# A change to a kernel

A Trainium2 kernel in Tile. Each change is traced through the code before it is run; then its result is given, and at the end why.

## The inputs

From the reference program:

~~~python
D_MODEL = 1024
BATCH = 1
SEQ = 512
DEPTH = 1
HG_HEADS = 4
HG_DK = 128
HG_DV = 128
HG_WIDTH = HG_HEADS * HG_DV
HG_CHUNK = 16
NSA_HEADS = 8
NSA_KV_HEADS = 2
NSA_HEAD_DIM = 64
NSA_WIDTH = NSA_HEADS * NSA_HEAD_DIM
KV_WIDTH = NSA_KV_HEADS * NSA_HEAD_DIM
CMP_BLOCK = 32
CMP_STRIDE = 16
CMP_HIDDEN = 256
SLC_BLOCK = 64
SLC_TOPK = 16
SLC_Q_BLOCK = 64
WINDOW = 512
Q_BLOCK = 128
ROPE_THETA = 500000.0
ROPE_DIM = NSA_HEAD_DIM // 4
D_FF = 2816
CONV_WIDTH = 3
EPS = 1e-6
MIX_WIDTH = HG_WIDTH + NSA_WIDTH
PROJ_SPLITS = (HG_WIDTH, HG_WIDTH, HG_WIDTH, HG_WIDTH, NSA_WIDTH, KV_WIDTH, KV_WIDTH, KV_WIDTH, KV_WIDTH, KV_WIDTH, KV_WIDTH, 3 * NSA_HEADS)
PROJ_WIDTH = sum(PROJ_SPLITS)
NEG_INF = -1e30
FORCE_SCORE = 1e4
kernel_name = 'hymba_hgrn2_nsa_convffn'
F32 = jnp.float32
_drawn_inputs = setup_inputs
def setup_inputs(seed: int = 0) -> dict:
    key = jax.random.key(seed)
    ks = jax.random.split(key, 24)
    def nrm(k, shape, scale):
        return jax.random.normal(k, shape, F32) * scale
    cmp_in = CMP_BLOCK * NSA_HEAD_DIM
    return {
        'x': nrm(ks[0], (BATCH, SEQ, D_MODEL), 1.0),
        'positions': jax.random.randint(ks[1], (BATCH, 1), 0, 1024, dtype=jnp.int32) + jnp.arange(SEQ, dtype=jnp.int32)[None, :],
        'ln1_gain': 1.0 + nrm(ks[2], (DEPTH, D_MODEL), 0.02),
        'w_in': nrm(ks[3], (DEPTH, D_MODEL, PROJ_WIDTH), D_MODEL ** -0.5),
        'hgrn_lb_param': nrm(ks[4], (DEPTH + 1, HG_WIDTH), 0.1),
        'hgrn_out_gain': 1.0 + nrm(ks[5], (DEPTH, HG_WIDTH), 0.02),
        'cmp_pe_k': nrm(ks[6], (DEPTH, CMP_BLOCK, NSA_HEAD_DIM), 0.1),
        'cmp_pe_v': nrm(ks[7], (DEPTH, CMP_BLOCK, NSA_HEAD_DIM), 0.1),
        'cmp_k_w1': nrm(ks[8], (DEPTH, cmp_in, CMP_HIDDEN), cmp_in ** -0.5),
        'cmp_k_w2': nrm(ks[9], (DEPTH, CMP_HIDDEN, NSA_HEAD_DIM), CMP_HIDDEN ** -0.5),
        'cmp_v_w1': nrm(ks[10], (DEPTH, cmp_in, CMP_HIDDEN), cmp_in ** -0.5),
        'cmp_v_w2': nrm(ks[11], (DEPTH, CMP_HIDDEN, NSA_HEAD_DIM), CMP_HIDDEN ** -0.5),
        'nsa_out_gain': 1.0 + nrm(ks[12], (DEPTH, NSA_WIDTH), 0.02),
        'w_o': nrm(ks[13], (DEPTH, MIX_WIDTH, D_MODEL), MIX_WIDTH ** -0.5),
        'ln2_gain': 1.0 + nrm(ks[14], (DEPTH, D_MODEL), 0.02),
        'ffn_w_gate': nrm(ks[15], (DEPTH, D_MODEL, D_FF), D_MODEL ** -0.5),
        'ffn_w_up': nrm(ks[16], (DEPTH, D_MODEL, D_FF), D_MODEL ** -0.5),
        'ffn_conv_w': nrm(ks[17], (DEPTH, CONV_WIDTH, D_FF), CONV_WIDTH ** -0.5),
        'ffn_conv_b': nrm(ks[18], (DEPTH, D_FF), 0.02),
        'ffn_w_down': nrm(ks[19], (DEPTH, D_FF, D_MODEL), D_FF ** -0.5),
        'final_gain': 1.0 + nrm(ks[20], (D_MODEL,), 0.02),
    }
def setup_inputs(seed=0):
    import zlib
    import numpy as np
    out = dict(_drawn_inputs(seed))
    spreads = {}
    factors = {'hgrn_out_gain': 7.792,
     'cmp_pe_k': 5.924,
     'nsa_out_gain': 4.891,
     'ln2_gain': 4.68,
     'ffn_conv_b': 6.711,
     'final_gain': 2.968}
    for name, (base, spread) in spreads.items():
        noise = np.random.default_rng([zlib.crc32(name.encode()), seed]).standard_normal(out[name].shape)
        drawn = base * np.exp(spread * noise) if base else spread * noise
        out[name] = __import__('jax').numpy.asarray(drawn.astype(out[name].dtype))
    for name, factor in factors.items():
        out[name] = (out[name] * factor).astype(out[name].dtype)
    return out
~~~

## The kernel

This version passes the check below. Parts that the changes do not touch are left out, as marked.

~~~python
from contextlib import ExitStack
import concourse.bass as bass
import concourse.tile as tile
from concourse import mybir
from concourse._compat import with_exitstack
F32 = mybir.dt.float32
F32R = mybir.dt.float32r
BF16 = mybir.dt.bfloat16
I32 = mybir.dt.int32
AF = mybir.ActivationFunctionType
ALU = mybir.AluOpType
AX = mybir.AxisListType
PSUM = bass.MemoryType.PSUM
P = 128
SEQ = 512
DM = 1024
KT = DM // P
NT = SEQ // P
D_FF = 2816
FB = D_FF // P
HD = 64
NB = 4
NCMP = 31
EPS = 1e-6
WSLOT = 1120
OFF_HQ, OFF_HF, OFF_HI, OFF_HG = 0, 512, 1024, 1536
OFF_NQ, OFF_KC, OFF_VC, OFF_KS, OFF_VS, OFF_KW, OFF_VW = 2048, 2560, 2688, 2816, 2944, 3072, 3200
C_ID, C_TRI, C_RST, C_II, C_INV, C_VAL, C_KEEP = 0, 128, 256, 768, 832, 833, 834
C_CAUS, C_CMP, C_END = 834, 962, 1474
@with_exitstack
def kernel_body(ctx: ExitStack, tc: tile.TileContext, ins, consts: bass.AP, out: bass.AP, dbg=None):
# ... lines 32 to 34 left out
    w_in = ins["w_in"][0].rearrange("(k p) c -> p k c", p=P)
# ... lines 36 to 39 left out
    cp = ctx.enter_context(tc.tile_pool(name="cp", bufs=1))
    wp = ctx.enter_context(tc.tile_pool(name="wp", bufs=4))
    sm = ctx.enter_context(tc.tile_pool(name="sm", bufs=4))
    def mm(o, lhsT, rhs, start, stop):
        nc.tensor.matmul(o, lhsT, rhs, start=start, stop=stop, skip_group_check=True)
    cst = cp.tile([P, C_KEEP], F32, name="cst")
    ident = cst[:, C_ID:C_ID + P]
    tri = cst[:, C_TRI:C_TRI + P].bitcast(I32)
    rst = cst[:, C_RST:C_RST + SEQ]
    ii = cst[:, C_II:C_II + HD]
    identb = cp.tile([P, P], BF16, name="identb")
    causb = cp.tile([P, P], BF16, name="causb")
    cmpb = cp.tile([P, NT * P], BF16, name="cmpb")
    mhalf = cp.tile([P, 12], F32, name="mhalf")
    nc.gpsimd.memset(mhalf, -0.5)
    halfpi = cp.tile([P, 1], F32, name="halfpi")
    nc.gpsimd.memset(halfpi, 1.5707963267948966)
    def bcast_row(src, n):
        return bass.AP(tensor=src.tensor, offset=src.offset, ap=[[0, P], [1, n]])
    vecT = cp.tile([P, 2, P], F32, name="vecT")
    def rstd_of(ss, n, width):
        ms = sm.tile([P, 12], F32, name="ms", tag="ms")
        nc.vector.tensor_scalar(ms[:, :width], ss, 1.0 / n, EPS, ALU.mult, ALU.add)
        rs = sm.tile([P, 12], F32, name="rs", tag="rs")
        nc.gpsimd.tensor_tensor(rs[:, :width], ms[:, :width], mhalf[:, :width], ALU.pow)
        return rs[:, :width]
    def stage(src, shape):
        n = shape[0] * shape[1]
        st = wp.tile([P, WSLOT], F32, name="ws", tag="ws", bufs=3)[:, :n]
        nc.sync.dma_start(st.rearrange("p (a b) -> p a b", a=shape[0]), src)
        return st
    def hilo(n):
        hi = wp.tile([P, WSLOT], F32R, name="wh", tag="wh")[:, :n]
        lo = wp.tile([P, WSLOT], F32R, name="wl", tag="wl")[:, :n]
        return hi, lo
    def split(dst_hi, dst_lo, src):
        nc.scalar.activation(dst_hi, src, AF.Copy)
        nc.vector.tensor_tensor(dst_lo, src, dst_hi.bitcast(F32), ALU.subtract)
    def chunk(src, shape):
        n = shape[0] * shape[1]
        st = stage(src, shape)
        hi, lo = hilo(n)
        split(hi, lo, st)
        v = lambda a: a.rearrange("p (a b) -> p a b", a=shape[0])
        return v(hi), v(lo)
    def mm3(o, ah, al, bh, bl, first, last):
        mm(o, ah, bh, first, False)
        mm(o, ah, bl, False, False)
        mm(o, al, bh, False, last)
    def norm_T(ps, tag, work, xt, gain_bc, hT, t):
        junk = work.tile([P, DM], F32, name="junk", tag="junk")
        ss = sm.tile([P, 1], F32, name="ss", tag="ss")
        nc.scalar.activation(junk, xt, AF.Square, accum_out=ss)
        rs = rstd_of(ss, DM, 1)
        nc.vector.scalar_tensor_tensor(junk, xt, rs, gain_bc, ALU.mult, ALU.mult)
        transp_split(ps, tag, junk, hT, t, 0, KT)
    def transp_split(ps, tag, src, hT, t, k0, n):
        for q in range(0, n, 4):
            pt = ps.tile([P, 4, P], F32, name="pt", tag=tag)
            for j in range(4):
                nc.tensor.transpose(pt[:, j, :], src[:, (q + j) * P:(q + j + 1) * P], ident)
            k = k0 + q
            split(hT[0][:, k:k + 4, t * P:(t + 1) * P], hT[1][:, k:k + 4, t * P:(t + 1) * P], pt)
    qp = ctx.enter_context(tc.tile_pool(name="qp", bufs=4))
    hTp = ctx.enter_context(tc.tile_pool(name="hTp", bufs=1))
    def new_hT():
        return (hTp.tile([P, KT, SEQ], F32R, name="hTh", tag="hTh"), hTp.tile([P, KT, SEQ], F32R, name="hTl", tag="hTl"))
    with ExitStack() as fc:
        ps = fc.enter_context(tc.tile_pool(name="ps", bufs=2, space=PSUM))
        fp = fc.enter_context(tc.tile_pool(name="fp", bufs=1))
        def bank(tag, bufs=2):
            return ps.tile([P, SEQ], F32, name="b" + tag, tag=tag, bufs=bufs)
        def unit(name, dt=F32):
            return fp.tile([P, SEQ], dt, name=name, tag="u", bufs=10)
        def hw(name):
            return fp.tile([P, SEQ], F32, name=name, tag="hw", bufs=5)
        xin = fp.tile([P, NT, DM], F32, name="xin", tag="xm")
        gln1 = qp.tile([P, DM], F32, name="gln1", tag="q")
# ... lines 118 to 126 left out
        hh, hl = hT
        vv = fp.tile([P, NT, 2, 2, 2, HD], F32R, name="vv")
        gates = fp.tile([P, NT, 3, 2, NB], F32, name="gates")
        wv = []
        for half in range(2):
            st = wp.tile([P, WSLOT], F32, name="ws", tag="ws", bufs=3)
            sv = st.rearrange("p (k c) -> p k c", k=4)
            nc.sync.dma_start(sv[:, :, 0:P], w_in[:, 4 * half:4 * half + 4, OFF_VS:OFF_VS + P])
            nc.sync.dma_start(sv[:, :, P:280], w_in[:, 4 * half:4 * half + 4, OFF_VW:OFF_VW + 152])
            hi, lo = hilo(WSLOT)
            split(hi, lo, st)
            wv.append((hi.rearrange("p (k c) -> p k c", k=4), lo.rearrange("p (k c) -> p k c", k=4)))
        for t in range(NT):
            o = bank("mm")[:, :280]
            tk = slice(t * P, (t + 1) * P)
            for k in range(KT):
                wh, wl = wv[k // 4]
                mm3(o, hh[:, k, tk], hl[:, k, tk], wh[:, k % 4, :], wl[:, k % 4, :], k == 0, k == KT - 1)
# ... lines 145 to 149 left out
        msk = fp.tile([P, C_END - C_KEEP], F32, name="msk", tag="k", bufs=4)
# ... lines 151 to 154 left out
        pos_i = fp.tile([P, SEQ], I32, name="pos_i", tag="u", bufs=10)
# ... lines 156 to 163 left out
        gnsa = fp.tile([P, 512], F32, name="gnsa")
        nc.sync.dma_start(gnsa, bcast_row(ins["nsa_out_gain"], 512))
        ghg = fp.tile([P, 512], F32, name="ghg")
        nc.sync.dma_start(ghg, bcast_row(ins["hgrn_out_gain"], 512))
        pv = bank("pt")
# ... lines 169 to 171 left out
        lbt = cp.tile([P, 8, 4], F32, name="lbt")
# ... lines 173 to 184 left out
        ctab, stab = unit("ctab"), unit("stab")
        nc.vector.tensor_copy(ang, pos_i)
        nc.vector.tensor_scalar(ang, ang, cst[:, C_INV:C_INV + 1], None, ALU.mult)
        MAGIC = 12582912.0
# ... lines 189 to 195 left out
        nc.scalar.activation(ctab, ang, AF.Sin, bias=halfpi, scale=-1.0)
        def proj_T(wh, wl):
            o = bank("mm")
            for k in range(KT):
                mm3(o, wh[:, k, :], wl[:, k, :], hh[:, k, :], hl[:, k, :], k == 0, k == KT - 1)
            return o
        def rope(p):
            sh, y = unit("sh"), unit("y")
            nc.vector.stream_shuffle(sh, p, list(range(8, 16)) + list(range(0, 8)) + list(range(16, 32)))
            nc.vector.tensor_tensor(y, p, ctab, ALU.mult)
            nc.vector.tensor_tensor(sh, sh, stab, ALU.mult)
            nc.vector.tensor_tensor(y, y, sh, ALU.add)
            return y
        kvx = []
        for which, off in enumerate((OFF_KC, OFF_VC)):
# ... lines 211 to 217 left out
            xx = fp.tile([P, 2, SEQ], F32, name="xx", tag="junk", bufs=2)
# ... lines 219 to 223 left out
            for s in range(2):
                xa = unit("xa")
# ... lines 226 to 231 left out
        qt2 = [[qp.tile([P, 2, SEQ], F32R, name=f"qs{g}{b}", tag="q") for b in range(2)] for g in range(2)]
        qs = [[qt2[g][b // 2][:, b % 2, :] for b in range(NB)] for g in range(2)]
# ... lines 234 to 249 left out
        kh = [fp.tile([P, 2, SEQ], F32R, name=f"kh{g}", tag="k", bufs=4) for g in range(2)]
        kl = [fp.tile([P, 2, SEQ], F32R, name=f"kl{g}", tag="k", bufs=4) for g in range(2)]
        for br, off in enumerate((OFF_KS, OFF_KW)):
# ... lines 253 to 260 left out
        kc = [fp.tile([P, 2, 32], F32R, name=f"kc{j}") for j in range(2)]
        vc = fp.tile([32, 2, 2, HD], F32R, name="vc")
        for a in (kc[0], kc[1], vc):
            nc.gpsimd.memset(a.bitcast(F32), 0.0)
        for which, (w1n, w2n) in enumerate((("cmp_k_w1", "cmp_k_w2"), ("cmp_v_w1", "cmp_v_w2"))):
            w2 = fp.tile([P, 2, 2, HD], F32, name="w2", tag="w2", bufs=2)
# ... lines 267 to 279 left out
            for m in range(2):
                hs = hid[m][:, :2 * NCMP]
                th = sm.tile([P, 2 * NCMP], F32, name="cth", tag="cth")
                ac = sm.tile([P, 2 * NCMP], F32, name="cac", tag="cac")
# ... lines 284 to 286 left out
            if which == 0:
                o = bank("ms", 1)[:, :2 * NCMP]
# ... lines 289 to 293 left out
            else:
                for g in range(2):
                    o = bank("ms", 1)[0:NCMP, :HD]
# ... lines 297 to 300 left out
        mix = fp.tile([P, NT, DM], F32, name="mix", tag="xm")
        def attention(g, i):
            n = P * (i + 1)
            tk = slice(i * P, (i + 1) * P)
            nmx = sm.tile([P, 3, NB], F32, name="nmx", tag="nmx")
            den = sm.tile([P, 3, NB], F32, name="den", tag="den")
            pcm = sm.tile([P, NB, 32], F32, name="pcm", tag="pcm", bufs=2)
            sc_ = bank("ms", 1)[:, :P]
            s3 = sc_.rearrange("p (b n) -> p b n", b=NB)
            mm(sc_, identb, cmpb[:, i * P:(i + 1) * P], True, False)
            for b in range(NB):
                mm(s3[:, b, :], qs[g][b][:, tk], kc[0][:, g, :], False, False)
                mm(s3[:, b, :], qs[g][b][:, tk], kc[1][:, g, :], False, True)
            nc.vector.tensor_reduce(nmx[:, 0, :], s3, AX.X, ALU.max)
            nc.vector.tensor_tensor(pcm, s3, nmx[:, 0, :].unsqueeze(2).broadcast_to([P, NB, 32]), ALU.subtract)
            nc.scalar.activation(pcm, pcm, AF.Exp)
            nc.vector.tensor_reduce(den[:, 0, :], pcm, AX.X, ALU.add)
            probs = []
            for b in range(NB):
                if i < 2:
                    s = bank("s")[:, :2 * n].rearrange("p (r n) -> p r n", r=2)
                    mm(s, qs[g][b][:, tk], kh[g][:, :, 0:n], True, False)
                    mm(s, qs[g][b][:, tk], kl[g][:, :, 0:n], False, False)
                    mm(s[:, :, i * P:n], identb, causb.unsqueeze(1).broadcast_to([P, 2, P]), False, True)
                    nc.vector.tensor_reduce(nmx[:, 1:3, b], s, AX.X, ALU.max, negate=True)
                    sv = [s[:, 0, :], s[:, 1, :]]
                    u = unit("pn")[:, :2 * n].rearrange("p (r n) -> p r n", r=2)
                    pn = [u[:, 0, :], u[:, 1, :]]
                else:
                    sv, pn = [], []
                    for r in range(2):
                        s = bank("s")[:, :n]
                        mm(s, qs[g][b][:, tk], kh[g][:, r, 0:n], True, False)
                        mm(s, qs[g][b][:, tk], kl[g][:, r, 0:n], False, False)
                        mm(s[:, i * P:n], identb, causb, False, True)
                        nc.vector.tensor_reduce(nmx[:, r + 1, b:b + 1], s, AX.X, ALU.max, negate=True)
                        sv.append(s)
                        pn.append(unit("pn")[:, :n])
                for r in range(2):
                    nc.scalar.activation(pn[r], sv[r], AF.Exp, bias=nmx[:, r + 1, b:b + 1], accum_out=den[:, r + 1, b:b + 1])
                probs.append(pn)
            nc.vector.reciprocal(den, den)
            nc.vector.tensor_tensor(den, den, gates[:, i, :, g, :], ALU.mult)
            if i == 0:
                nc.vector.tensor_scalar(den[:, 0, :], den[:, 0, :], cst[:, C_VAL:C_VAL + 1], None, ALU.mult)
            nc.vector.tensor_tensor(pcm, pcm, den[:, 0, :].unsqueeze(2).broadcast_to([P, NB, 32]), ALU.mult)
            for b in range(NB):
                for r in range(2):
                    nc.vector.tensor_scalar(probs[b][r], probs[b][r], den[:, r + 1, b:b + 1], None, ALU.mult)
            o = bank("o", 1)
            blocks = [(r, j) for r in range(2) for j in range(i + 1)]
            pt = bank("pt")[0:32, :]
            for b in range(NB):
                nc.tensor.transpose(pt[:, b * P:(b + 1) * P], pcm[:, b, :], ident)
            ph, pl = (fp.tile([P, SEQ], F32R, name=nm, tag=nm, bufs=2) for nm in ("ph", "pl"))
            split(ph[0:32, :], pl[0:32, :], pt)
            lhs = vc[:, g].rearrange("p a d -> p (a d)")
            mm(o, lhs, ph[0:32, :], True, False)
            mm(o, lhs, pl[0:32, :], False, False)
            for r, j in blocks:
                pt = bank("pt")
                for b in range(NB):
                    nc.tensor.transpose(pt[:, b * P:(b + 1) * P], probs[b][r][:, j * P:(j + 1) * P], ident)
                ph, pl = (fp.tile([P, SEQ], F32R, name=nm, tag=nm, bufs=2) for nm in ("ph", "pl"))
                split(ph, pl, pt)
                lhs = vv[:, j, r, g].rearrange("p a d -> p (a d)")
                mm(o, lhs, ph, False, False)
                mm(o, lhs, pl, False, (r, j) == blocks[-1])
            osb = hw("osb")
            nc.scalar.activation(osb, o, AF.Copy)
            on = bank("ms", 1)[:, :NB * HD]
            for b in range(NB):
                mm(on[:, b * HD:(b + 1) * HD], osb[:, b * P:(b + 1) * P], ii, True, True)
            head_norm(on, NB, HD, gnsa[:, g * 256:(g + 1) * 256], mix[:, i, 512 + g * 256:512 + (g + 1) * 256])
        def head_norm(o, nh, d, gain, dst):
            o3, d3, g3 = ((a.rearrange("p (h d) -> p h d", h=nh) if len(a.shape) == 2 else a) for a in (o, dst, gain))
            sq = fp.tile([P, SEQ], F32, name="sq", tag="hw", bufs=5)[:, :nh * d]
            nc.scalar.activation(sq, o, AF.Square)
            ss = sm.tile([P, NB], F32, name="ss4", tag="ss4")
            nc.vector.tensor_reduce(ss, sq.rearrange("p (h d) -> p h d", h=nh), AX.X, ALU.add)
            rs = rstd_of(ss, d, nh)
            s3 = sq.rearrange("p (h d) -> p h d", h=nh)
            nc.vector.tensor_tensor(s3, o3, rs.unsqueeze(2).broadcast_to([P, nh, d]), ALU.mult)
            nc.vector.tensor_tensor(d3, s3, g3, ALU.mult)
        vh = [fp.tile([P, NT, 256], F32, name=f"vh{j}", tag="junk", bufs=2) for j in range(2)]
        at = fp.tile([P, SEQ], F32, name="at")
        nc.gpsimd.memset(at, 0.0)
        def hgrn_nat(off, c0):
            ws = [chunk(w_in[:, 4 * a:4 * a + 4, off + c0:off + c0 + 256], (4, 256)) for a in range(2)]
            for t in range(NT):
                o = bank("mm")[:, :256]
                tk = slice(t * P, (t + 1) * P)
                for k in range(KT):
                    wh, wl = ws[k // 4]
                    mm3(o, hh[:, k, tk], hl[:, k, tk], wh[:, k % 4, :], wl[:, k % 4, :], k == 0, k == KT - 1)
                if off == OFF_HI:
                    nc.scalar.activation(vh[c0 // 256][:, t, :], o, AF.Copy)
                else:
                    d = mix[:, t, c0:c0 + 256]
                    th = hw("gth")[:, :256]
                    nc.scalar.activation(th, o, AF.Tanh, scale=0.5)
                    nc.vector.scalar_tensor_tensor(th, th, 1.0, o, ALU.add, ALU.mult)
                    nc.vector.scalar_tensor_tensor(d, th, 0.5, ghg[:, c0:c0 + 256], ALU.mult, ALU.mult)
        hq, hq2, hkg = {}, {}, {}
        def hgrn_fq(h):
            wh, wl = chunk(w_in[:, :, OFF_HF + h * P:OFF_HF + (h + 1) * P], (KT, P))
            pf = proj_T(wh, wl)
            th = hw("hth")
            nc.scalar.activation(th, pf, AF.Tanh, scale=0.5)
            kg = fp.tile([P, 2, SEQ], F32, name=f"kg{h}", tag="k", bufs=4)
            nc.vector.tensor_scalar(th, th, fb_[:, h:h + 1], fa_[:, h:h + 1], ALU.mult, ALU.add)
            nc.vector.tensor_scalar(kg[:, 0, :], th, -1.0, 1.0, ALU.mult, ALU.add)
            nc.scalar.activation(th, th, AF.Ln)
            nc.vector.tensor_tensor_scan(kg[:, 1, :], rst, th, 0.0, ALU.mult, ALU.add)
            hkg[h] = kg
            wh, wl = chunk(w_in[:, :, OFF_HQ + h * P:OFF_HQ + (h + 1) * P], (KT, P))
            pq = proj_T(wh, wl)
            if h % 2 == 0:
                hq2[h // 2] = qp.tile([P, 2, SEQ], F32, name=f"hq{h}", tag="q")
            q = hq2[h // 2][:, h % 2, :]
            nc.scalar.activation(q, pq, AF.Copy)
            hq[h] = q
        def hgrn_head(h):
            q, k, G = hq[h], hkg[h][:, 0, :], hkg[h][:, 1, :]
            def rel(name, w, at):
                d = hw(name)
                v = lambda a: a.rearrange("p (n w) -> p n w", w=w)
                nc.vector.tensor_tensor(v(d), v(G), v(G)[:, :, at:at + 1].broadcast_to([P, SEQ // w, w]), ALU.subtract)
                return d
            d0 = rel("d0", 32, 15)
            q0, k0 = unit("q0"), unit("k0")
            nc.scalar.activation(q0, d0, AF.Exp)
            nc.scalar.activation(k0, d0, AF.Exp, scale=-1.0)
            nc.vector.tensor_tensor(q0, q0, q, ALU.mult)
            nc.vector.tensor_tensor(k0, k0, k, ALU.mult)
            pa = bank("s")
            for t in range(NT):
                ts = slice(t * P, (t + 1) * P)
                mm(pa[:, ts], k0[:, ts], q0[:, ts], True, True)
            for w in (64, 32):
                e = rel(f"e{w}", 2 * w, w - 1)
                m = unit(f"m{w}")
                ev, mv, qv, kv = (a.rearrange("p (n s w) -> p n s w", s=2, w=w) for a in (e, m, q, k))
                nc.scalar.activation(mv[:, :, 0, :], ev[:, :, 0, :], AF.Exp, scale=-1.0)
                nc.scalar.activation(mv[:, :, 1, :], ev[:, :, 1, :], AF.Exp)
                nc.vector.tensor_tensor(mv[:, :, 0, :], mv[:, :, 0, :], kv[:, :, 0, :], ALU.mult)
                nc.vector.tensor_tensor(mv[:, :, 1, :], mv[:, :, 1, :], qv[:, :, 1, :], ALU.mult)
                for c in range(0, SEQ, 2 * w):
                    r = c % P
                    mm(pa[r:r + w, c + w:c + 2 * w], m[:, c:c + w], m[:, c + w:c + 2 * w], True, True)
            tv = lambda a: a.rearrange("p (t c) -> p t c", t=NT)
            nc.vector.copy_predicated(tv(at), tri.unsqueeze(1).broadcast_to([P, NT, P]), tv(pa))
            qg, kg = unit("qg"), unit("kg")
            eg = hw("eg")
            dd = rel("dd", P, P - 1)
            nc.scalar.activation(eg, G, AF.Exp)
            nc.vector.tensor_tensor(qg[:, P:], eg[:, P:], q[:, P:], ALU.mult)
            nc.scalar.activation(kg[:, :3 * P], dd[:, :3 * P], AF.Exp, scale=-1.0)
            nc.vector.tensor_tensor(kg[:, :3 * P], kg[:, :3 * P], k[:, :3 * P], ALU.mult)
            far = hw("far")
            nc.vector.tensor_scalar(far[:, 0:P], kg[:, 0:P], eg[:, 2 * P - 1:2 * P], None, ALU.mult)
            nc.vector.tensor_scalar(far[:, P:2 * P], qg[:, 3 * P:], eg[:, 3 * P - 1:3 * P], None, ALU.mult)
            kt = lambda t: kg[:, t * P:(t + 1) * P]
            qt = lambda t: qg[:, t * P:(t + 1) * P]
            pairs = [(0, 2, far[:, 0:P], qt(2)), (0, 3, far[:, 0:P], far[:, P:2 * P]), (1, 2, kt(1), qt(2)), (1, 3, kt(1), far[:, P:2 * P])]
            near = [(0, 1, kt(0), qt(1)), (2, 3, kt(2), qt(3))]
            blk = {}
            for lst in (pairs, near):
                pb = bank("s")
                ab = unit("ab")
                for j, (s, c, a, b) in enumerate(lst):
                    mm(pb[:, j * P:(j + 1) * P], a, b, True, True)
                    blk[s, c] = ab[:, j * P:(j + 1) * P]
                nc.scalar.activation(ab[:, :len(lst) * P], pb[:, :len(lst) * P], AF.Copy)
            for t in range(NT):
                blk[t, t] = at[:, t * P:(t + 1) * P]
            o = bank("o", 1)
            for c in range(NT):
                for s in range(c, -1, -1):
                    mm(o[:, c * P:(c + 1) * P], blk[s, c], vh[h // 2][:, s, (h % 2) * P:(h % 2 + 1) * P], s == c, s == 0)
            gs = mix[:, :, h * P:(h + 1) * P]
            head_norm(o, NT, P, gs, gs)
        hgrn_nat(OFF_HI, 0)
        attention(0, 0)
        hgrn_nat(OFF_HI, 256)
        attention(0, 1)
        hgrn_nat(OFF_HG, 0)
        attention(0, 2)
        hgrn_nat(OFF_HG, 256)
        attention(0, 3)
        for h in range(NB):
            hgrn_fq(h)
            attention(1, h)
# ... lines 494 to 496 left out
        x_sb = [qp.tile([P, DM], F32, name=f"x{t}", tag="q") for t in range(NT)]
# ... lines 498 to 514 left out
    with ExitStack() as fc:
        ps = fc.enter_context(tc.tile_pool(name="ps2", bufs=4, space=PSUM))
        fp = fc.enter_context(tc.tile_pool(name="fp2", bufs=1))
        gln2 = fp.tile([P, DM], F32, name="gln2")
        nc.sync.dma_start(gln2, bcast_row(ins["ln2_gain"], DM))
        gfin = fp.tile([P, DM], F32, name="gfin")
# ... lines 521 to 527 left out
        def ffn_T(w, m):
            wh, wl = chunk(w[:, :, m * P:(m + 1) * P], (KT, P))
            o = ps.tile([P, SEQ], F32, name="gu", tag="gu")
            for k in range(KT):
                mm3(o, wh[:, k, :], wl[:, k, :], h2[0][:, k, :], h2[1][:, k, :], k == 0, k == KT - 1)
            return o
        acts = {}
        def block(m):
            pg = ffn_T(w_gate, m)
            cg = fp.tile([P, SEQ], F32, name="cg", tag="cg", bufs=3)
# ... lines 538 to 543 left out
            ah = fp.tile([P, SEQ], F32R, name="ah", tag="ah", bufs=10)
            al = fp.tile([P, SEQ], F32R, name="al", tag="al", bufs=10)
            split(ah, al, cg)
            acts[m] = (ah, al)
        def down_one(blocks, ws, t, h):
            tk = slice(t * P, (t + 1) * P)
            hs = slice(h * 512, (h + 1) * 512)
            o = ps.tile([P, SEQ], F32, name="dn", tag="dn")
            nb = len(blocks)
            for j, m in enumerate(blocks):
                wh, wl = ws[j // 2]
                ah, al = acts[m]
                mm3(o, ah[:, tk], al[:, tk], wh[:, j % 2, :], wl[:, j % 2, :], j == 0, j == nb - 1)
            nc.vector.tensor_tensor(x_sb[t][:, hs], o, x_sb[t][:, hs], ALU.add)
        def down_w(blocks, h):
            hs = slice(h * 512, (h + 1) * 512)
            return [chunk(w_down[:, blocks[j]:blocks[j] + 2, hs], (2, 512)) for j in range(0, len(blocks), 2)]
        def down(blocks):
            for h in range(2):
                ws = down_w(blocks, h)
                for t in range(NT):
                    down_one(blocks, ws, t, h)
# ... lines 566 to 571 left out
        last = groups[-1]
        ws = [down_w(last, h) for h in range(2)]
        for t in range(NT):
            for h in range(2):
                down_one(last, ws[h], t, h)
            junk = fp.tile([P, DM], F32, name="junk", tag="junk", bufs=2)
            ss = sm.tile([P, 1], F32, name="ss", tag="ss")
# ... lines 579 to 582 left out
class _Work:
    def __init__(self, pool):
        self.pool = pool
    def tile(self, shape, dt, name, tag):
        return self.pool.tile(shape, dt, name=name, tag=tag, bufs=2)
_INS = ['x', 'positions', 'ln1_gain', 'w_in', 'hgrn_lb_param', 'hgrn_out_gain', 'cmp_pe_k', 'cmp_pe_v',
        'cmp_k_w1', 'cmp_k_w2', 'cmp_v_w1', 'cmp_v_w2', 'nsa_out_gain', 'w_o', 'ln2_gain',
        'ffn_w_gate', 'ffn_w_up', 'ffn_conv_w', 'ffn_conv_b', 'ffn_w_down', 'final_gain']
def _constants():
# ... lines 592 to 597 left out
    for i in range(NT):
        ok = (16 * n[None, :] + 31 <= (i * P + r)[:, None]) & (n[None, :] < NCMP)
        c[:, C_CMP + i * P:C_CMP + (i + 1) * P] = np.tile(np.where(ok, 0.0, -1e30), (1, NB))
    c[:, C_TRI:C_TRI + P] = r[None, :] >= r[:, None]
    c[:, C_RST:C_RST + SEQ] = np.arange(SEQ)[None, :] % P != 0
    c[:, C_II:C_II + HD] = np.concatenate([np.eye(HD)] * 2)
    half = 8
# ... lines 605 to 610 left out
def kernel(**inputs):
# ... lines 612 to 618 left out
    for name in _INS:
        a = _np.ascontiguousarray(inputs[name])
        arrays[f"in_{name}_dram"] = a
        ins[name] = nc.dram_tensor(f"in_{name}_dram", a.shape, _mybir.dt.from_np(a.dtype), kind="ExternalInput").ap()
    c = _constants()
    arrays["in_consts_dram"] = c
    consts = nc.dram_tensor("in_consts_dram", c.shape, _mybir.dt.from_np(c.dtype), kind="ExternalInput").ap()
    o = nc.dram_tensor("out_0_dram", (1, SEQ, DM), _mybir.dt.from_np(_np.dtype("float32")), kind="ExternalOutput").ap()
# ... lines 627 to 631 left out
~~~

## The check

Each version is built for the chip and then run in the instruction-level simulator with its race detector on. The run must end, and the outputs must be finite and agree with the reference within bounds. A version can fail by a data race, a semaphore race, a deadlock, NaN or inf, wrong values, a read of memory that it has not written, or a refusal by the build. The simulator fills memory that was never written with NaN and refuses most reads of bytes that still belong to an earlier tile. Tile gives a tile its slot at its first write; tiles of one tag take their slots in the order in which the code first writes them, while other ready work may be reordered; a deadlock over slots is found when the kernel is built.

## Change 1, to the kernel above

~~~diff
--- before.py
+++ after.py
@@ -22,7 +22,8 @@
 NB = 4
 NCMP = 31
 EPS = 1e-6
-WSLOT = 1120
+WSLOT = 1024
+PNB, UB = 8, 6
 OFF_HQ, OFF_HF, OFF_HI, OFF_HG = 0, 512, 1024, 1536
 OFF_NQ, OFF_KC, OFF_VC, OFF_KS, OFF_VS, OFF_KW, OFF_VW = 2048, 2560, 2688, 2816, 2944, 3072, 3200
 C_ID, C_TRI, C_RST, C_II, C_INV, C_VAL, C_KEEP = 0, 128, 256, 768, 832, 833, 834
@@ -95,7 +96,7 @@
         transp_split(ps, tag, junk, hT, t, 0, KT)
     def transp_split(ps, tag, src, hT, t, k0, n):
         for q in range(0, n, 4):
-            pt = ps.tile([P, 4, P], F32, name="pt", tag=tag)
+            pt = ps.tile([P, 4, P], F32, name="pt", tag=tag, bufs=3 if tag == "pt" else 4)
             for j in range(4):
                 nc.tensor.transpose(pt[:, j, :], src[:, (q + j) * P:(q + j + 1) * P], ident)
             k = k0 + q
@@ -107,10 +108,11 @@
     with ExitStack() as fc:
         ps = fc.enter_context(tc.tile_pool(name="ps", bufs=2, space=PSUM))
         fp = fc.enter_context(tc.tile_pool(name="fp", bufs=1))
-        def bank(tag, bufs=2):
+        def bank(tag):
+            bufs = {"pt": 3, "o": 1}.get(tag, 2)
             return ps.tile([P, SEQ], F32, name="b" + tag, tag=tag, bufs=bufs)
         def unit(name, dt=F32):
-            return fp.tile([P, SEQ], dt, name=name, tag="u", bufs=10)
+            return fp.tile([P, SEQ], dt, name=name, tag="u", bufs=UB)
         def hw(name):
             return fp.tile([P, SEQ], F32, name=name, tag="hw", bufs=5)
         xin = fp.tile([P, NT, DM], F32, name="xin", tag="xm")
@@ -128,20 +130,21 @@
         vv = fp.tile([P, NT, 2, 2, 2, HD], F32R, name="vv")
         gates = fp.tile([P, NT, 3, 2, NB], F32, name="gates")
         wv = []
-        for half in range(2):
-            st = wp.tile([P, WSLOT], F32, name="ws", tag="ws", bufs=3)
-            sv = st.rearrange("p (k c) -> p k c", k=4)
-            nc.sync.dma_start(sv[:, :, 0:P], w_in[:, 4 * half:4 * half + 4, OFF_VS:OFF_VS + P])
-            nc.sync.dma_start(sv[:, :, P:280], w_in[:, 4 * half:4 * half + 4, OFF_VW:OFF_VW + 152])
-            hi, lo = hilo(WSLOT)
+        for k0, nk in ((0, 3), (3, 3), (6, 2)):
+            st = wp.tile([P, WSLOT], F32, name="ws", tag="ws", bufs=3)[:, :nk * 280]
+            sv = st.rearrange("p (k c) -> p k c", k=nk)
+            nc.sync.dma_start(sv[:, :, 0:P], w_in[:, k0:k0 + nk, OFF_VS:OFF_VS + P])
+            nc.sync.dma_start(sv[:, :, P:280], w_in[:, k0:k0 + nk, OFF_VW:OFF_VW + 152])
+            hi = fp.tile([P, WSLOT], F32R, name="wvh", tag="k", bufs=4)[:, :nk * 280]
+            lo = qp.tile([P, WSLOT], F32R, name="wvl", tag="q")[:, :nk * 280]
             split(hi, lo, st)
-            wv.append((hi.rearrange("p (k c) -> p k c", k=4), lo.rearrange("p (k c) -> p k c", k=4)))
+            for k in range(nk):
+                wv.append((hi[:, k * 280:(k + 1) * 280], lo[:, k * 280:(k + 1) * 280]))
         for t in range(NT):
             o = bank("mm")[:, :280]
             tk = slice(t * P, (t + 1) * P)
             for k in range(KT):
-                wh, wl = wv[k // 4]
-                mm3(o, hh[:, k, tk], hl[:, k, tk], wh[:, k % 4, :], wl[:, k % 4, :], k == 0, k == KT - 1)
+                mm3(o, hh[:, k, tk], hl[:, k, tk], wv[k][0], wv[k][1], k == 0, k == KT - 1)
             ov = o[:, 0:256].rearrange("p (r g d) -> p r g d", r=2, g=2)
             split(vv[:, t, :, :, 1, :], vv[:, t, :, :, 0, :], ov)
             gt = gates[:, t].rearrange("p a b c -> p (a b c)")
@@ -152,7 +155,7 @@
         nc.gpsimd.tensor_copy(identb, ident)
         nc.gpsimd.tensor_copy(causb, msk[:, 0:P])
         nc.gpsimd.tensor_copy(cmpb, msk[:, P:])
-        pos_i = fp.tile([P, SEQ], I32, name="pos_i", tag="u", bufs=10)
+        pos_i = fp.tile([P, SEQ], I32, name="pos_i", tag="u", bufs=UB)
         nc.sync.dma_start(pos_i, bcast_row(ins["positions"], SEQ))
         vec = unit("vec")
         nc.gpsimd.memset(vec[:, :2 * P], 0.0)
@@ -285,7 +288,7 @@
                 nc.vector.scalar_tensor_tensor(ac, th, 1.0, hs, ALU.add, ALU.mult)
                 act.append(ac)
             if which == 0:
-                o = bank("ms", 1)[:, :2 * NCMP]
+                o = bank("pt")[:, :2 * NCMP]
                 for m in range(2):
                     mm(o, w2[:, m].rearrange("p a d -> p (a d)"), act[m], m == 0, m == 1)
                 o3 = o.rearrange("p (g n) -> p g n", g=2)
@@ -293,85 +296,94 @@
                 nc.vector.scalar_tensor_tensor(kc[1][:, :, 0:NCMP], o3, 0.5, kc[0][:, :, 0:NCMP].bitcast(F32), ALU.mult, ALU.subtract)
             else:
                 for g in range(2):
-                    o = bank("ms", 1)[0:NCMP, :HD]
+                    o = bank("pt")[0:NCMP, :HD]
                     for m in range(2):
                         mm(o, act[m][:, g * NCMP:(g + 1) * NCMP], w2[:, m, 0, :], m == 0, m == 1)
                     nc.scalar.activation(vc[0:NCMP, g, 1, :], o, AF.Copy, scale=0.5)
                     nc.vector.scalar_tensor_tensor(vc[0:NCMP, g, 0, :], o, 0.5, vc[0:NCMP, g, 1, :].bitcast(F32), ALU.mult, ALU.subtract)
         mix = fp.tile([P, NT, DM], F32, name="mix", tag="xm")
-        def attention(g, i):
+        rden = {}
+        def softmax_parts(g, i, r):
             n = P * (i + 1)
             tk = slice(i * P, (i + 1) * P)
-            nmx = sm.tile([P, 3, NB], F32, name="nmx", tag="nmx")
-            den = sm.tile([P, 3, NB], F32, name="den", tag="den")
-            pcm = sm.tile([P, NB, 32], F32, name="pcm", tag="pcm", bufs=2)
-            sc_ = bank("ms", 1)[:, :P]
-            s3 = sc_.rearrange("p (b n) -> p b n", b=NB)
-            mm(sc_, identb, cmpb[:, i * P:(i + 1) * P], True, False)
+            nmx = sm.tile([P, 2, NB], F32, name="nmx", tag="nmx")
+            den = sm.tile([P, 2, NB], F32, name="den", tag="den")
+            if r == 0:
+                pcm = sm.tile([P, NB, 32], F32, name="pcm", tag="pcm", bufs=2)
+                sc_ = bank("s")[:, :P]
+                s3 = sc_.rearrange("p (b n) -> p b n", b=NB)
+                mm(sc_, identb, cmpb[:, i * P:(i + 1) * P], True, False)
+                for b in range(NB):
+                    mm(s3[:, b, :], qs[g][b][:, tk], kc[0][:, g, :], False, False)
+                    mm(s3[:, b, :], qs[g][b][:, tk], kc[1][:, g, :], False, True)
+                nc.vector.tensor_reduce(nmx[:, 0, :], s3, AX.X, ALU.max)
+                nc.vector.tensor_tensor(pcm, s3, nmx[:, 0, :].unsqueeze(2).broadcast_to([P, NB, 32]), ALU.subtract)
+                nc.scalar.activation(pcm, pcm, AF.Exp)
+                den = den[:, 0, :]
+                nc.vector.tensor_reduce(den, pcm, AX.X, ALU.add)
+                nc.vector.reciprocal(den, den)
+                nc.vector.tensor_tensor(den, den, gates[:, i, 0, g, :], ALU.mult)
+                if i == 0:
+                    nc.vector.tensor_scalar(den, den, cst[:, C_VAL:C_VAL + 1], None, ALU.mult)
+                nc.vector.tensor_tensor(pcm, pcm, den.unsqueeze(2).broadcast_to([P, NB, 32]), ALU.mult)
+                return [[pcm[:, b, :] for b in range(NB)]]
+            two = r == 3
+            nr = 2 if two else 1
+            probs = [[] for _ in range(nr)]
             for b in range(NB):
-                mm(s3[:, b, :], qs[g][b][:, tk], kc[0][:, g, :], False, False)
-                mm(s3[:, b, :], qs[g][b][:, tk], kc[1][:, g, :], False, True)
-            nc.vector.tensor_reduce(nmx[:, 0, :], s3, AX.X, ALU.max)
-            nc.vector.tensor_tensor(pcm, s3, nmx[:, 0, :].unsqueeze(2).broadcast_to([P, NB, 32]), ALU.subtract)
-            nc.scalar.activation(pcm, pcm, AF.Exp)
-            nc.vector.tensor_reduce(den[:, 0, :], pcm, AX.X, ALU.add)
-            probs = []
+                s = bank("s")[:, :nr * n]
+                s3 = s.rearrange("p (r n) -> p r n", r=nr)
+                kk = (lambda a: a[g][:, :, 0:n]) if two else (lambda a: a[g][:, r - 1:r, 0:n])
+                mm(s3, qs[g][b][:, tk], kk(kh), True, False)
+                mm(s3, qs[g][b][:, tk], kk(kl), False, False)
+                mm(s3[:, :, i * P:n], identb, causb.unsqueeze(1).broadcast_to([P, nr, P]), False, True)
+                nc.vector.tensor_reduce(nmx[:, :nr, b], s3, AX.X, ALU.max, negate=True)
+                u = fp.tile([P, SEQ], F32, name="pn", tag="pn", bufs=PNB)[:, :nr * n].rearrange("p (r n) -> p r n", r=nr)
+                for j in range(nr):
+                    nc.scalar.activation(u[:, j, :], s3[:, j, :], AF.Exp, bias=nmx[:, j, b:b + 1], accum_out=den[:, j, b:b + 1])
+                    probs[j].append(u[:, j, :])
+            r0 = 1 if two else r
+            den = den[:, :nr, :]
+            nc.vector.reciprocal(den, den)
+            nc.vector.tensor_tensor(den, den, gates[:, i, r0:r0 + nr, g, :], ALU.mult)
             for b in range(NB):
-                if i < 2:
-                    s = bank("s")[:, :2 * n].rearrange("p (r n) -> p r n", r=2)
-                    mm(s, qs[g][b][:, tk], kh[g][:, :, 0:n], True, False)
-                    mm(s, qs[g][b][:, tk], kl[g][:, :, 0:n], False, False)
-                    mm(s[:, :, i * P:n], identb, causb.unsqueeze(1).broadcast_to([P, 2, P]), False, True)
-                    nc.vector.tensor_reduce(nmx[:, 1:3, b], s, AX.X, ALU.max, negate=True)
-                    sv = [s[:, 0, :], s[:, 1, :]]
-                    u = unit("pn")[:, :2 * n].rearrange("p (r n) -> p r n", r=2)
-                    pn = [u[:, 0, :], u[:, 1, :]]
-                else:
-                    sv, pn = [], []
-                    for r in range(2):
-                        s = bank("s")[:, :n]
-                        mm(s, qs[g][b][:, tk], kh[g][:, r, 0:n], True, False)
-                        mm(s, qs[g][b][:, tk], kl[g][:, r, 0:n], False, False)
-                        mm(s[:, i * P:n], identb, causb, False, True)
-                        nc.vector.tensor_reduce(nmx[:, r + 1, b:b + 1], s, AX.X, ALU.max, negate=True)
-                        sv.append(s)
-                        pn.append(unit("pn")[:, :n])
-                for r in range(2):
-                    nc.scalar.activation(pn[r], sv[r], AF.Exp, bias=nmx[:, r + 1, b:b + 1], accum_out=den[:, r + 1, b:b + 1])
-                probs.append(pn)
-            nc.vector.reciprocal(den, den)
-            nc.vector.tensor_tensor(den, den, gates[:, i, :, g, :], ALU.mult)
-            if i == 0:
-                nc.vector.tensor_scalar(den[:, 0, :], den[:, 0, :], cst[:, C_VAL:C_VAL + 1], None, ALU.mult)
-            nc.vector.tensor_tensor(pcm, pcm, den[:, 0, :].unsqueeze(2).broadcast_to([P, NB, 32]), ALU.mult)
+                for j in range(nr):
+                    nc.vector.tensor_scalar(probs[j][b], probs[j][b], den[:, j, b:b + 1], None, ALU.mult)
+            return probs
+        pend = []
+        def flush(keep):
+            while len(pend) > keep:
+                pend.pop(0)()
+        def pv(o, lhs, rows, srcs, first, last):
+            pt = bank("pt")[0:rows, :]
             for b in range(NB):
-                for r in range(2):
-                    nc.vector.tensor_scalar(probs[b][r], probs[b][r], den[:, r + 1, b:b + 1], None, ALU.mult)
-            o = bank("o", 1)
-            blocks = [(r, j) for r in range(2) for j in range(i + 1)]
-            pt = bank("pt")[0:32, :]
-            for b in range(NB):
-                nc.tensor.transpose(pt[:, b * P:(b + 1) * P], pcm[:, b, :], ident)
-            ph, pl = (fp.tile([P, SEQ], F32R, name=nm, tag=nm, bufs=2) for nm in ("ph", "pl"))
-            split(ph[0:32, :], pl[0:32, :], pt)
-            lhs = vc[:, g].rearrange("p a d -> p (a d)")
-            mm(o, lhs, ph[0:32, :], True, False)
-            mm(o, lhs, pl[0:32, :], False, False)
-            for r, j in blocks:
-                pt = bank("pt")
+                nc.tensor.transpose(pt[:, b * P:(b + 1) * P], srcs[b], ident)
+            ph, pl = (fp.tile([P, SEQ], F32R, name=nm, tag=nm, bufs=2)[0:rows, :] for nm in ("ph", "pl"))
+            split(ph, pl, pt)
+            flush(0)
+            def go():
+                mm(o, lhs, ph, first, False)
+                mm(o, lhs, pl, False, last)
+            pend.append(go)
+        obank = {}
+        def weighted(g, i, r, probs):
+            if r == 0:
+                obank[g, i] = bank("o")
+                pv(obank[g, i], vc[:, g].rearrange("p a d -> p (a d)"), 32, probs[0], True, False)
+                return
+            for a, pr in enumerate(probs):
+                br = a if r == 3 else r - 1
+                for j in range(i + 1):
+                    lhs = vv[:, j, br, g].rearrange("p a d -> p (a d)")
+                    pv(obank[g, i], lhs, P, [pr[b][:, j * P:(j + 1) * P] for b in range(NB)], False, br == 1 and j == i)
+            if br == 1:
+                flush(0)
+                osb = hw("osb")
+                nc.scalar.activation(osb, obank[g, i], AF.Copy)
+                on = bank("pt")[:, :NB * HD]
                 for b in range(NB):
-                    nc.tensor.transpose(pt[:, b * P:(b + 1) * P], probs[b][r][:, j * P:(j + 1) * P], ident)
-                ph, pl = (fp.tile([P, SEQ], F32R, name=nm, tag=nm, bufs=2) for nm in ("ph", "pl"))
-                split(ph, pl, pt)
-                lhs = vv[:, j, r, g].rearrange("p a d -> p (a d)")
-                mm(o, lhs, ph, False, False)
-                mm(o, lhs, pl, False, (r, j) == blocks[-1])
-            osb = hw("osb")
-            nc.scalar.activation(osb, o, AF.Copy)
-            on = bank("ms", 1)[:, :NB * HD]
-            for b in range(NB):
-                mm(on[:, b * HD:(b + 1) * HD], osb[:, b * P:(b + 1) * P], ii, True, True)
-            head_norm(on, NB, HD, gnsa[:, g * 256:(g + 1) * 256], mix[:, i, 512 + g * 256:512 + (g + 1) * 256])
+                    mm(on[:, b * HD:(b + 1) * HD], osb[:, b * P:(b + 1) * P], ii, True, True)
+                head_norm(on, NB, HD, gnsa[:, g * 256:(g + 1) * 256], mix[:, i, 512 + g * 256:512 + (g + 1) * 256])
         def head_norm(o, nh, d, gain, dst):
             o3, d3, g3 = ((a.rearrange("p (h d) -> p h d", h=nh) if len(a.shape) == 2 else a) for a in (o, dst, gain))
             sq = fp.tile([P, SEQ], F32, name="sq", tag="hw", bufs=5)[:, :nh * d]
@@ -422,12 +434,23 @@
             hq[h] = q
         def hgrn_head(h):
             q, k, G = hq[h], hkg[h][:, 0, :], hkg[h][:, 1, :]
-            def rel(name, w, at):
+            B = SEQ // 32
+            v = lambda a: a.rearrange("p (n w) -> p n w", w=32)
+            def rel(name, at):
                 d = hw(name)
-                v = lambda a: a.rearrange("p (n w) -> p n w", w=w)
-                nc.vector.tensor_tensor(v(d), v(G), v(G)[:, :, at:at + 1].broadcast_to([P, SEQ // w, w]), ALU.subtract)
+                nc.vector.tensor_tensor(v(d), v(G), v(G)[:, :, at:at + 1].broadcast_to([P, B, 32]), ALU.subtract)
                 return d
-            d0 = rel("d0", 32, 15)
+            fac = sm.tile([P, 13, NT], F32, name="fac", tag="fac", bufs=2)
+            eb = sm.tile([P, NT, 4], F32, name="eb", tag="eb", bufs=2)
+            nc.scalar.activation(eb.rearrange("p t j -> p (t j)"), v(G)[:, :, 31], AF.Exp)
+            nc.gpsimd.memset(fac, 1.0)
+            e = lambda j: eb[:, :, j]
+            f = lambda j: fac[:, j, :]
+            gp = lambda o, a, b: nc.gpsimd.tensor_tensor(o, a, b, ALU.mult)
+            for o, a, b in ((1, None, 0), (2, 1, 1), (3, 2, 2), (12, 3, 3), (6, None, 3), (5, 6, 2), (4, 5, 1), (9, None, 2), (10, None, 1)):
+                gp(f(o), e(b), f(0) if a is None else f(a))
+            fv = lambda j, n: fac[:, j:j + n, :].rearrange("p j t -> p t j")
+            d0 = rel("d0", 15)
             q0, k0 = unit("q0"), unit("k0")
             nc.scalar.activation(q0, d0, AF.Exp)
             nc.scalar.activation(k0, d0, AF.Exp, scale=-1.0)
@@ -437,60 +460,69 @@
             for t in range(NT):
                 ts = slice(t * P, (t + 1) * P)
                 mm(pa[:, ts], k0[:, ts], q0[:, ts], True, True)
-            for w in (64, 32):
-                e = rel(f"e{w}", 2 * w, w - 1)
-                m = unit(f"m{w}")
-                ev, mv, qv, kv = (a.rearrange("p (n s w) -> p n s w", s=2, w=w) for a in (e, m, q, k))
-                nc.scalar.activation(mv[:, :, 0, :], ev[:, :, 0, :], AF.Exp, scale=-1.0)
-                nc.scalar.activation(mv[:, :, 1, :], ev[:, :, 1, :], AF.Exp)
-                nc.vector.tensor_tensor(mv[:, :, 0, :], mv[:, :, 0, :], kv[:, :, 0, :], ALU.mult)
-                nc.vector.tensor_tensor(mv[:, :, 1, :], mv[:, :, 1, :], qv[:, :, 1, :], ALU.mult)
-                for c in range(0, SEQ, 2 * w):
-                    r = c % P
-                    mm(pa[r:r + w, c + w:c + 2 * w], m[:, c:c + w], m[:, c + w:c + 2 * w], True, True)
+            dx = rel("dx", 31)
+            qe, kx = unit("qe"), unit("kx")
+            nc.scalar.activation(qe, G, AF.Exp)
+            nc.scalar.activation(kx, dx, AF.Exp, scale=-1.0)
+            nc.vector.tensor_tensor(qe, qe, q, ALU.mult)
+            nc.vector.tensor_tensor(kx, kx, k, ALU.mult)
+            t4 = lambda a: a.rearrange("p (t j w) -> p t j w", t=NT, w=32)
+            m = hw("m")
+            mv = t4(m)
+            bc = lambda a, n: a.unsqueeze(3).broadcast_to([P, NT, n, 32])
+            nc.vector.tensor_tensor(mv[:, :, 0:2, :], t4(kx)[:, :, 0:2, :], bc(fv(10, 2), 2), ALU.mult)
+            nc.vector.tensor_tensor(mv[:, :, 2:4, :], t4(qe)[:, :, 2:4, :], bc(fv(8, 2), 2), ALU.mult)
+            for t in range(NT):
+                c = t * P
+                mm(pa[0:64, c + 64:c + 128], m[:, c:c + 64], m[:, c + 64:c + 128], True, True)
+                for r in (0, 64):
+                    mm(pa[r:r + 32, c + r + 32:c + r + 64], kx[:, c + r:c + r + 32], qe[:, c + r + 32:c + r + 64], True, True)
             tv = lambda a: a.rearrange("p (t c) -> p t c", t=NT)
             nc.vector.copy_predicated(tv(at), tri.unsqueeze(1).broadcast_to([P, NT, P]), tv(pa))
-            qg, kg = unit("qg"), unit("kg")
-            eg = hw("eg")
-            dd = rel("dd", P, P - 1)
-            nc.scalar.activation(eg, G, AF.Exp)
-            nc.vector.tensor_tensor(qg[:, P:], eg[:, P:], q[:, P:], ALU.mult)
-            nc.scalar.activation(kg[:, :3 * P], dd[:, :3 * P], AF.Exp, scale=-1.0)
-            nc.vector.tensor_tensor(kg[:, :3 * P], kg[:, :3 * P], k[:, :3 * P], ALU.mult)
-            far = hw("far")
-            nc.vector.tensor_scalar(far[:, 0:P], kg[:, 0:P], eg[:, 2 * P - 1:2 * P], None, ALU.mult)
-            nc.vector.tensor_scalar(far[:, P:2 * P], qg[:, 3 * P:], eg[:, 3 * P - 1:3 * P], None, ALU.mult)
-            kt = lambda t: kg[:, t * P:(t + 1) * P]
-            qt = lambda t: qg[:, t * P:(t + 1) * P]
-            pairs = [(0, 2, far[:, 0:P], qt(2)), (0, 3, far[:, 0:P], far[:, P:2 * P]), (1, 2, kt(1), qt(2)), (1, 3, kt(1), far[:, P:2 * P])]
-            near = [(0, 1, kt(0), qt(1)), (2, 3, kt(2), qt(3))]
-            blk = {}
-            for lst in (pairs, near):
-                pb = bank("s")
-                ab = unit("ab")
-                for j, (s, c, a, b) in enumerate(lst):
-                    mm(pb[:, j * P:(j + 1) * P], a, b, True, True)
-                    blk[s, c] = ab[:, j * P:(j + 1) * P]
-                nc.scalar.activation(ab[:, :len(lst) * P], pb[:, :len(lst) * P], AF.Copy)
-            for t in range(NT):
-                blk[t, t] = at[:, t * P:(t + 1) * P]
-            o = bank("o", 1)
+            nc.vector.tensor_tensor(t4(kx)[:, 0:3], t4(kx)[:, 0:3], fv(4, 4)[:, 0:3].unsqueeze(3).broadcast_to([P, 3, 4, 32]), ALU.mult)
+            nc.vector.tensor_tensor(t4(qe)[:, 1:4], t4(qe)[:, 1:4], fv(0, 4)[:, 1:4].unsqueeze(3).broadcast_to([P, 3, 4, 32]), ALU.mult)
+            pt = bank("pt")[:, :3 * P]
+            for t in range(3):
+                nc.tensor.transpose(pt[:, t * P:(t + 1) * P], kx[:, t * P:(t + 1) * P], ident)
+            kn = hw("kn")[:, :3 * P]
+            nc.scalar.activation(kn, pt, AF.Copy)
+            pst = bank("pt")[:, :3 * P]
+            V = lambda t: vh[h // 2][:, t, (h % 2) * P:(h % 2 + 1) * P]
+            for t in range(3):
+                mm(pst[:, t * P:(t + 1) * P], kn[:, t * P:(t + 1) * P], V(t), True, True)
+            st = hw("st")[:, :3 * P]
+            nc.vector.tensor_copy(st[:, 0:P], pst[:, 0:P])
+            for t in (1, 2):
+                nc.vector.scalar_tensor_tensor(st[:, t * P:(t + 1) * P], st[:, (t - 1) * P:t * P], fac[:, 12, t:t + 1], pst[:, t * P:(t + 1) * P], ALU.mult, ALU.add)
+            o = bank("o")
             for c in range(NT):
-                for s in range(c, -1, -1):
-                    mm(o[:, c * P:(c + 1) * P], blk[s, c], vh[h // 2][:, s, (h % 2) * P:(h % 2 + 1) * P], s == c, s == 0)
+                oc = o[:, c * P:(c + 1) * P]
+                mm(oc, at[:, c * P:(c + 1) * P], V(c), True, c == 0)
+                if c:
+                    mm(oc, qe[:, c * P:(c + 1) * P], st[:, (c - 1) * P:c * P], False, True)
             gs = mix[:, :, h * P:(h + 1) * P]
             head_norm(o, NT, P, gs, gs)
-        hgrn_nat(OFF_HI, 0)
-        attention(0, 0)
-        hgrn_nat(OFF_HI, 256)
-        attention(0, 1)
-        hgrn_nat(OFF_HG, 0)
-        attention(0, 2)
-        hgrn_nat(OFF_HG, 256)
-        attention(0, 3)
+        units = [(g, i, r) for g in range(2) for i in range(NT) for r in ((0, 3) if i < 2 else (0, 1, 2))]
+        todo = []
+        def attention(g):
+            with tc.high_priority(offset=100000):
+                for u in units:
+                    if u[0] != g:
+                        continue
+                    pr = softmax_parts(*u)
+                    if todo:
+                        weighted(*todo.pop())
+                    todo.append((*u, pr))
+                if g == 1:
+                    weighted(*todo.pop())
+        for c0 in (0, 256):
+            hgrn_nat(OFF_HI, c0)
+        attention(0)
+        for c0 in (0, 256):
+            hgrn_nat(OFF_HG, c0)
+        attention(1)
         for h in range(NB):
             hgrn_fq(h)
-            attention(1, h)
             if h:
                 hgrn_head(h - 1)
         hgrn_head(NB - 1)
@@ -599,7 +631,7 @@
         ok = (16 * n[None, :] + 31 <= (i * P + r)[:, None]) & (n[None, :] < NCMP)
         c[:, C_CMP + i * P:C_CMP + (i + 1) * P] = np.tile(np.where(ok, 0.0, -1e30), (1, NB))
     c[:, C_TRI:C_TRI + P] = r[None, :] >= r[:, None]
-    c[:, C_RST:C_RST + SEQ] = np.arange(SEQ)[None, :] % P != 0
+    c[:, C_RST:C_RST + SEQ] = np.arange(SEQ)[None, :] % 32 != 0
     c[:, C_II:C_II + HD] = np.concatenate([np.eye(HD)] * 2)
     half = 8
     inv = (np.float32(500000.0) ** (-np.arange(half, dtype=np.float32) * np.float32(2.0) / np.float32(16.0))).astype(np.float32)
~~~

### Trace

1. Hunks in order.
   - `WSLOT` goes from 1120 to 1024. `PNB, UB = 8, 6` are added.
   - `transp_split` gives tag "pt" 3 buffers and any other tag 4.
   - `bank` takes only a tag: "pt" 3, "o" 1, else 2. `unit` has 6 slots.
   - The V weights load in three pieces, hi in tag "k", lo in tag "q".
   - `pos_i` follows `UB`.
   - The compression outputs move from bank "ms" to "pt".
   - `attention` becomes `softmax_parts`, `pv` and `weighted`, with lists `todo` and `pend` and a tag "pn".
   - `hgrn_head` uses 32-column cumulative sums, factor tiles `fac` and `eb`, and a running state `st`.
   - The driver runs each group's attention at high priority.
   - `C_RST` resets every 32.

2. PSUM. Before: mm 2, pt 2, ms 1, s 2, o 1 = 8 banks. After: mm 2, pt 3, s 2, o 1 = 8. In the second pool gu 4 + dn 4 = 8, and the 4 in `transp_split` matches that pool's `bufs=4`. No printed call still uses "ms" or passes a second argument to `bank`. Calls in the omitted lines cannot be judged.

3. V weights. Pieces (0,3), (3,3), (6,2) append 3+3+2 = 8 entries, so `wv[k]` covers k=0..7. The widest is 840 columns, within 1024. The DMA's second part is `P:280`, 152 columns: 3200+152 = 3352, the projection width. Slots: "k" takes three `wvh` and then `msk`, four in all; "q" takes `gln1` and three `wvl`, four in all. The next users (`kh`/`kl`, `qt2`) are first written after the V projection and the mask copies in code order. Both tags hold 4096-byte tiles, so neither grows.

4. Does a smaller `WSLOT` break `chunk`? Printed shapes are (4,256), (KT,P) = (8,128) and (2,512), each 1024. They fit exactly.

5. SBUF bytes per partition, from the printed tiles.
   - wp 11×4096 = 45056, qp 16384, hTp 32768.
   - fp: xm 16384, junk 8192, vv 8192, gates 384, k 16384, u 12288, hw 10240, pn 16384, gnsa+ghg 4096, kc 512, vc 1024, w2 2048, ph+pl 8192, at 2048 = 106368.
   - cp about 6.2 KB. sm about 4.4 KB, with pcm, cth, cac and the new fac 416 and eb 128.
   - Sum about 211,200 of 212,992 if 208 KiB are usable. The change adds 16384−8192−4224+544, about 4.5 KB. The margin is near 1.8 KB, and an omitted large tile would break it; none is printed. This stays a risk, not a finding.

6. Do six "u" slots suffice? Printed users: `pos_i`, `vec`, `ctab`, `stab`; then `sh` and `y` in `rope`; `xa`; then `q0, k0, qe, kx` per head. With ctab and stab held, rope has four left for two tiles. A head holds four. The old `pn` use is gone from this tag. The range-reduction temporaries are partly left out.

7. Do the delayed reads exhaust "pn"? Each non-compressed unit takes four. At unit (0,2,1) four are written, then (0,2,0) is consumed. At (0,2,2) four more make eight, then `weighted` consumes (0,2,1). Unit (0,3,0) takes only `pcm`, and (0,2,2) is consumed after it. Eight is the maximum. `pcm` never has more than two alive. At the end of `attention(0)`, unit (0,3,2) stays in `todo`; `hgrn_nat` touches neither pn, ph nor bank "o", and `attention(1)` consumes it after its first unit. Group 1 ends with `weighted(*todo.pop())`.

8. Deferred matmuls: `pv` n writes `ph` n, then `flush(0)` runs product n−1, then n is appended. With two ph slots, tile n takes the slot of n−2, whose product was issued in `pv` n−1. Before `osb` reads bank "o", `if br == 1: flush(0)` issues the last product. For r=1 `br` is 0, so the accumulation stays open into r=2, whose last product carries the stop flag. The next bank "o" tile is first written after that read.

9. Softmax indices. For r=3, nr=2, n≤256, so at most 512 columns: one bank. For r=1,2 the slice `r-1:r` selects the branch and `gates[:, i, r0:r0+nr, g, :]` is 1:2 or 2:3. `den[:, :nr, :]` is filled for every b by `accum_out` before the reciprocal. For r=0 only row 0 is written and read, so no unwritten NaN is read.

10. Factors, with Ej = exp of block j's total. `fac` is first filled with 1. f1=E0, f2=E0E1, f3=E0E1E2, f12=all four; f6=E3, f5=E3E2, f4=E3E2E1, f7=1; f9=E2, f10=E1, f8=f11=1. The Pool tuples read `f(1)` after it is written, on the same partitions, and Tile supplies the waits. SBUF operands only, so Pool may run them.

11. Scores inside a chunk. G restarts each 32, so `qe` = q·exp(G) and `kx` = k·exp(G31−G). Blocks (0,1) and (2,3) need only kx·qe: written at r=0 and r=64. Blocks 0,1 to 2,3: block 0 gets E1, block 1 gets 1, query block 2 gets 1, block 3 gets E2, which is right. Diagonal blocks use the centre at 15. Every block that `tri` keeps is thus overwritten or diagonal. Exponents of `qe` and `kx` are non-positive.

12. Operand rank: `bc(fv(10, 2), 2)` has steps over t, j and a zero step over w, three free dimensions. The Trainium skill's page on DVE scalar operands describes the two-tensor layout as three 3-D patterns, so it fits. The [P,3,4,32] forms have the same rank.

13. State. Transposing `kx` chunks gives [position, dk]; `mm(pst, kn, V)` gives [dk, dv]. `st[1] = st[0]*f12(1)+pst[1]`, likewise for 2. Chunk c reads `st` c−1 with qe scaled by f0..f3. Chunk 0 skips it. The update has one PSUM tensor input, as the PSUM page demands.

14. Could the start flag for chunk 2 of bank "o" come before chunk 1's accumulate, which waits for `st`? The Trainium skill's PSUM page says a first matmul clears bits for the whole bank and touched quadrants, so that order would lose a partial sum. Tile gives TensorE writes to one bank of a tensor queue order, which preserves the written order: start c, accumulate c, start c+1.

15. Slot cycles under the high priority. "hw" order is attention 0, gth, attention 1, then heads; a head holds few at once (d0, dx, m, kn, st, sq in sequence). "pt" in a head: pt, read into `kn`, then pst. "k" for `kg` follows all attention reads of kh/kl. Every wait points back in code order, so the priority alone makes no cycle.

16. Names: `def pv` replaces the earlier `pv` tile only after its use; `rden` is unused. The `C_RST` change agrees with the 32-wide `v(G)` views.

17. Weighing: no certain fault appears. The riskiest accesses are the deferred `ph` reads, closed by `flush(0)` with two slots, and the state accumulate in "o", closed by queue order. The remaining doubt is space and omitted "u" users. The forecast is a pass.

Verdict before the run: it passes the check (chance of passing: 77 in 100).

### Result

The version deadlocked.

~~~text
DeadlockException: Deadlock detected!
Tile fac_3123 (needed by I-3126, InstMemset from kernel.py::446) is waiting for a slot of tag 'fac' (without tag= or offset=, a tile's tag is its name) of pool 'sm' (bufs=2); all of that tag's slots are held by fac_2814, fac_2969.
Tile sh_500 (needed by I-502, InstStreamShuffle from kernel.py::207) is waiting for a slot of tag 'u' of pool 'fp' (bufs=6); all of that tag's slots are held by ctab_356, stab_357, xa_411, xa_414, xa_455, xa_458.
Tile bmm_569 (needed by I-570, InstMatmult from kernel.py::45) is waiting for a slot of tag 'mm' of pool 'ps' (bufs=2); all of that tag's slots are held by bmm_475, bmm_520.
Tile ws_796 (needed by I-797, InstDMACopy from kernel.py::70) is waiting for a slot of tag 'ws' (without tag= or offset=, a tile's tag is its name) of pool 'wp' (bufs=3); all of that tag's slots are held by ws_766, ws_776, ws_786.
If the tiles on a line above must be live at the same time, raise bufs= for their tag or give some of them another tag.
  line 659, in kernel: with _tile.TileContext(nc) as tc:
~~~

## Trying a fix

The line for `sh_500` is the root: all six "u" slots are held by `ctab_356`, `stab_357` and four `xa` tiles. The loops `for which` and `for s in range(2)` make 2×2 = 4 `xa` tiles, likely read only by the compression products, which stand after the later ropes. `ctab` and `stab` are needed until the last rope, and each rope also holds `sh` and `y`: at least 2+4+2 = 8 slots, and `UB` fell from 10 to 6. The blocked rope holds up `bmm_569`; the stalled program then keeps the `ws` and `fac` slots. A repair can give the four `xa` tiles room. Even `UB = 8` would cost 4096 bytes against an estimated margin of 1.8 KB. Tag "pn" has eight equal slots, idle until attention, so `xa` can use those.

~~~diff
--- before.py
+++ after.py
@@ -226,5 +226,5 @@
             ab = []
             for s in range(2):
-                xa = unit("xa")
+                xa = fp.tile([P, SEQ], F32, name="xa", tag="pn", bufs=PNB)
                 xav = xa.rearrange("p (j g n) -> p j g n", j=8, g=2)
                 pe = vecT[:, 1, 16 * which + 8 * s:16 * which + 8 * s + 8]
~~~

The ropes then have six "u" slots for `ctab`, `stab`, `sh` and `y`, as many as the old ten left beside four `xa` tiles. The "pn" tiles of attention come later in code order and need the compression results anyway, so taking over `xa` slots closes no cycle. No bytes are added. What remains is the tight SBUF total and faults that the deadlock hid, in the head factors or in left-out lines; a pass is more likely than not. Chance of passing: 80 in 100.

The patched version passed the check.

The run confirms that moving `xa` to "pn" clears the deadlock; the patched version was not run on a chip. It cures the fault and keeps `UB = 6`. The reads of `xa` stand in left-out lines; the message shows only that its four tiles were still held when `sh` waited. "need the compression results anyway" is false: the products before `pn` read `qs`, `kh` and `kl`. Up to four `pn` tiles may now wait for the last reads of `xa`, an overlap given up.

## Why change 1 failed

The rule comes from the message: a tile waits while every slot of its tag is held. In straight code like this kernel's, as many slots as the tag has tiles alive at once in code order are enough. Fewer can do where the last reader of a holder can run ahead of the waiting tile; the build stops where that reader itself waits, directly or through slots of other tags, for the blocked work. Before the change `bufs=10` covered the `rope` calls that follow the `xa` loop.

On a chip. The build stops while the instructions are being ordered, so no program exists and nothing reaches a chip.

The trace in hindsight. Step 6 went wrong: "With ctab and stab held, rope has four left for two tiles." It listed `xa` as a user of the tag but assumed without checking that its tiles were dead by the time of `rope`. Printed code pointed the other way: `kvx = []` and the `xa` loop stand before the `qt2` and `kh` projections, while `w1n, w2n` first appear in the loop after them.

Step 15's "Every wait points back in code order" is also false: `sh` waits for releases by later compression work. The high-priority block was checked for cycles, the reduced tag was not. Step 17 mentions omitted "u" users as a doubt, yet the printed ones suffice. The patched version leaves the high-priority block as it was and passes. The sums of steps 2, 5 and 7 stand.

To carry over. When a change lowers the `bufs` of a shared tag, list the printed tiles of that tag with their last readers, and count those still alive at each first write; a holder whose last reader stands later in the code than the waiting tile can close a cycle.
